# A change to a kernel

A Trainium2 kernel in raw Bass. Each change is traced through the code before it is run; then its result is given, and at the end why.

## The inputs

From the reference program:

~~~python
D_MODEL = 1024
BATCH = 1
SEQ = 256
DEPTH = 1
DEC_BATCH = 8
DEC_SEQ = 1
PAST_LEN = 2048
PAGE_SIZE = 128
D_RNN = D_MODEL
RNN_HEADS = 16
RNN_BLOCK = D_RNN // RNN_HEADS
CONV_W = 4
RG_C = 8.0
SSD_EXPAND = 2
D_INNER = SSD_EXPAND * D_MODEL
SSD_HEAD_DIM = 64
SSD_HEADS = D_INNER // SSD_HEAD_DIM
SSD_GROUPS = 4
HEADS_PER_GROUP = SSD_HEADS // SSD_GROUPS
D_STATE = 128
SSD_CONV_DIM = D_INNER + 2 * SSD_GROUPS * D_STATE
CHUNK = 128
N_EXPERTS = 32
TOP_K = 4
D_EXPERT = D_MODEL
SWIGLU_LIMIT = 7.0
SWIGLU_ALPHA = 1.702
EXPERT_BLOCK = 128
EPS = 1e-6
IN_SPLITS = (D_RNN,
             2 * D_RNN,
             2 * D_RNN + D_INNER,
             2 * D_RNN + D_INNER + SSD_CONV_DIM,
             2 * D_RNN + D_INNER + SSD_CONV_DIM + SSD_HEADS,
             2 * D_RNN + D_INNER + SSD_CONV_DIM + SSD_HEADS + D_MODEL)
N_IN = IN_SPLITS[-1] + D_MODEL
kernel_name = 'hybrid_rglru_ssd_moe_step'
~~~

The reference program's inputs, by name, type and shape:

~~~text
x_prompt: float32 [1, 256, 1024]
x_sample: float32 [8, 1, 1024]
state_lru_conv: float32 [1, 8, 3, 1024]
state_lru_h: float32 [1, 8, 1024]
state_ssd_conv: float32 [1, 8, 3, 3072]
state_ssd: float32 [1, 8, 32, 64, 128]
norm_mix: float32 [1, 1024]
w_in: float32 [1, 1024, 9248]
conv_lru_w: float32 [1, 4, 1024]
conv_lru_b: float32 [1, 1024]
w_rg: float32 [1, 16, 64, 64]
b_rg: float32 [1, 16, 64]
w_ig: float32 [1, 16, 64, 64]
b_ig: float32 [1, 16, 64]
lam: float32 [1, 1024]
w_proj_a: float32 [1, 1024, 1024]
conv_ssd_w: float32 [1, 4, 3072]
conv_ssd_b: float32 [1, 3072]
dt_bias: float32 [1, 32]
a_log: float32 [1, 32]
d_skip: float32 [1, 32]
ssd_norm: float32 [1, 2048]
w_proj_b: float32 [1, 2048, 1024]
w_out: float32 [1, 1024, 1024]
norm_ffn: float32 [1, 1024]
w_router: float32 [1, 1024, 32]
b_router: float32 [1, 32]
w_gate_up: float32 [1, 32, 1024, 2048]
b_gate_up: float32 [1, 32, 2048]
w_down: float32 [1, 32, 1024, 1024]
b_down: float32 [1, 32, 1024]
norm_final: float32 [1024]
~~~

## The kernel

This version passes the check below. Parts that the changes do not touch are left out, as marked.

~~~python
from contextlib import ExitStack
import concourse.bass as bass
from concourse import mybir
from concourse.alu_op_type import AluOpType as ALU
ACT = mybir.ActivationFunctionType
F32 = mybir.dt.float32
U32 = mybir.dt.uint32
I32 = mybir.dt.int32
AXX = mybir.AxisListType.X
P = 128
D = 1024
KT = D // P
TP = 256
TS = 8
# ... lines 15 to 20 left out
HEADS, HD, GROUPS, NS = 32, 64, 4, 128
HPG = HEADS // GROUPS
E, TOPK, SLOTS = 32, 4, 64
# ... lines 24 to 32 left out
FILLED = sum(map(len, FILL))
SLOT = 2048
# ... lines 35 to 39 left out
QUAD = 4 * SLOTS
# ... lines 41 to 44 left out
def build(nc, a):
    with ExitStack() as ctx:
        def sb(name, shape, dt=F32):
            return ctx.enter_context(nc.sbuf_tensor(name, shape, dt))
        def sem(name):
            return ctx.enter_context(nc.semaphore(name))
        ring = sb("ring", [P, NSLOT * SLOT])
        pc_t = sb("plain_conv", [P, (NPLAIN + NCONV) * NT])
        plain_t, conv_t = pc_t[:, 0:NPLAIN * NT], pc_t[:, NPLAIN * NT:(NPLAIN + NCONV) * NT]
        xT_t = sb("xT", [P, KT * NT])
        exn_t = sb("exn", [P, SLOT + KT * NT])
        ex_t, xnT_t = exn_t[:, 0:SLOT], exn_t[:, SLOT:SLOT + KT * NT]
        ident = sb("ident", [P, P])
        ones = sb("ones", [P, P])
        before = sb("before", [P, P])
        cmask = sb("cmask", [P, P])
        slot_no = sb("slot_no", [P, (MAXP + 1) * SLOTS])
        cvec = sb("cvec", [P, CW + 1, NCONV])
        vec = sb("vec", [P, 88])
        rstd_t = sb("rstd", [P, 4 * NT])
# ... lines 65 to 70 stand in the diff
        ex = ex_t[0:HEADS, 0:P].rearrange("p (h c) -> p h c", c=P // HEADS)
        stream = [ring[:, s * SLOT:(s + 1) * SLOT] for s in range(NSLOT)]
        wide = [ring[:, s * WIDE:(s + 1) * WIDE] for s in range(6)]
        wide += [exn_t[:, 0:WIDE], pc_t[:, NPLAIN * NT - SLOT:NPLAIN * NT + SLOT]]
        A0 = 4 * SLOT
        def arena(start, size):
            return ring[:, A0 + start:A0 + start + size]
        cin = arena(0, NCONV * CIN).rearrange("p (t n) -> p t n", n=CIN)
        T0 = NCONV * CIN
        x_sq = [arena(T0, D), arena(T0 + D, D), arena(T0 + 2 * D, D)]
        x_diag = arena(T0 + 3 * D, 3 * P).rearrange("p (t n) -> p t n", n=P)
        rows_c = arena(T0 + 3 * D + 3 * P, P)
        ssq0, rms0 = small[:, 136:139], small[:, 140:143]
# ... lines 84 to 93 left out
        lt = [small[:, 8 * i:8 * i + 8] for i in range(5)]
        h0T = small[:, 64:128].rearrange("p (t b) -> p t b", b=TS)
        dsk = small[:, 128:130]
# ... lines 97 to 108 left out
        tok = small[:, 384:512].rearrange("p (w h) -> p w h", w=4)
        last = small[:, 512:576].rearrange("p (c h) -> p c h", c=2)
        wdec = small[:, 576:672].rearrange("p (w h) -> p w h", w=3)
        tmp_s = small[:, 192:384]
# ... lines 113 to 126 left out
        x_s = small[:, 256:384].rearrange("p (l b) -> p l b", b=TS)
        xds = small[:, 256:384].rearrange("p (t b) -> p t b", b=TS)
        ys = small[:, 0:128].rearrange("p (t b) -> p t b", b=TS)
# ... lines 130 to 133 left out
        pick = plain_t[:, 6656:6656 + 3 * QUAD].rearrange("p (t w s) -> p t w s", t=3, w=4)
        u_tok = conv_t[:, SLOT:SLOT + 3 * D].rearrange("p (t d) -> p t d", t=3)
        rows_out = u_tok
# ... lines 137 to 151 left out
        slot_of = scratch(3, E + 2)
# ... lines 153 to 164 left out
        def xt_at(u, c, n):
            return xt_halves[u][c // 4][:, QUAD * (c % 4):QUAD * (c % 4) + n]
        w_router = plain_t[:, 3 * D:3 * D + KT * E].rearrange("p (k e) -> p k e", k=KT)
        b_router = small[:, 672:704]
        n_ffn_x = small[:, 704:712]
        column_of = small[:, 712:728].rearrange("p (g c) -> p g c", g=GROUPS)
        eps_col = small[:, 728:729]
        row_of = arena(6144, GROUPS * P).rearrange("p (g c) -> p g c", g=GROUPS)[0:GROUPS]
        y_rms = rstd[0:GROUPS, 0, :]
        ROWS = (P, P, TS)
# ... lines 175 to 178 left out
        ps = [ctx.enter_context(nc.psum_tensor(f"bank{i}", [P, 512], F32)) for i in range(8)]
# ... lines 180 to 200 left out
                nc.tensor.wait_ge(emptied[who], nth[prev] + 1)
            return bank(name)
        def take_bank(eng, name):
            eng.wait_ge(filled, index[name] + 1)
            return bank(name)
        names = """a_ready scale_ready y_half y_half_copied ac_stored acc2_emptied acc_emptied acc_ready bc_stored bias_loaded cdec_exp
            cdec_ready comb_emptied comb_filled consts_set conv_done conv_step da_exp dec_exp dec_in diag_ready
            dskip_loaded dskip_spread dt_exp dt_z ex_set fin_filled fin_rms final_loaded half0_landed half1_landed fs_stored0 fs_stored1
            g1_ready ga_ready gated_ready gates_exp gates_in gates_loaded gates_set gates_zeroed gu_emptied h_ready
            ha_ready heads_loaded hist_loaded hist_stored hl_stored ht_filled ht_ready ident_set lam_abs lam_exp
            m_ready mark_ready merged_ready out_ready outer_ready passes_ready pg_filled pg_marked pg_ready pgt_ready
            pick_e_ready pick_ready sum_half rms_ready router_loaded sg_ready silu_done smp_ready sq_sum sqrt_done
# ... lines 213 to 219 stand in the diff
        m_spread, c_spread = [sem(f"m_spread{i}") for i in range(2)], [sem(f"c_spread{i}") for i in range(2)]
        x_loaded = [sem(f"x_loaded{t}") for t in range(3)]
        bc_landed = [sem(f"bc_landed{i}") for i in range(2)]
        w_landed = [sem(f"w_landed{i}") for i in range(MSLOT)]
        p_comb = ps[6:8]
        p_u = [[ps[2], ps[6]], [ps[3], ps[7]], [ps[4], ps[0]]]
        u_junk = [[plain_t[:, o:o + 512] for o in pair] for pair in ((512, 1536), (1024, 2048), (2560, 4608))]
        p_logits, p_rank0, p_rank12, p_total = ps[5], ps[1], ps[2], ps[1]
        p_first = [[ps[3], ps[4]], [ps[5], ps[6]], [ps[2], ps[2]], [ps[3], ps[3]]]
        p_xt, p_y, p_ht, p_pg = ps[0:4], ps[4:6], ps[6], ps[7]
        p_rows = [ps[0:2], ps[2:4], ps[6:8]]
        p_gu = [ps[0:2], ps[2:4]]
# ... lines 232 to 240 left out
        def mm(out, w, x, start, stop):
            return nc.tensor.matmul(out, w, x, start=start, stop=stop)
        block = ctx.enter_context(nc.Block())
        @block.sync
        def _(sp):
# ... lines 246 to 292 left out
            for w, k in ((a["w_proj_a"], KT), (a["w_proj_b"], 2 * KT), (a["w_out"], KT)):
                width = SLOT // k
                wv = w[0].rearrange("(k p) c -> p k c", p=P)
                for c in range(D // width):
# ... lines 297 to 302 left out
                    if k == 2 * KT and c == 4:
                        sp.wait_ge(S["yz_ready"], GROUPS + 1)
# ... lines 305 to 325 left out
            def load_pair(i, r, j, first=0, final=False):
                for c in range(first, CHUNKS):
# ... lines 328 to 335 left out
            load_pair(0, 0, 0, first=MSLOT)
            sp.dma_start(n_final, a["norm_final"].rearrange("(o d) -> o d", o=1).to_broadcast([P, D])).then_inc(S["final_loaded"], 16)
# ... lines 338 to 345 left out
            with sp.If(n_passes > 1):
# ... lines 347 to 360 left out
        def _(pool):
            link = linker(pool, pool_step)
            nc.gpsimd.memset(ones[:, :], 1.0)
            link(nc.gpsimd.memset(ident[:, :], 0.0))
            nc.gpsimd.affine_select(out=ident[:, :], in_=ident[:, :], compare_op=ALU.not_equal, fill=1.0,
# ... lines 366 to 388 left out
            def outer_product(i):
                nc.gpsimd.tensor_tensor(outer[0], bc[0][:, i, 0].unsqueeze(1).to_broadcast([P, 16, NS]),
                                        x_s[:, :, i].unsqueeze(2).to_broadcast([P, 16, NS]), ALU.mult).then_inc(S["outer_ready"], 1)
# ... lines 392 to 397 left out
            def spread(dst, c, g, landed):
                nc.gpsimd.dma_start(dst, ac_dram[HPG * g:HPG * g + HPG, CHUNK * c:CHUNK * c + CHUNK].unsqueeze(0)
                                    .to_broadcast([P, HPG, CHUNK])).then_inc(landed, 16)
            def load_bc(half):
                for g in range(GROUPS):
                    src = bc_dram[4 * half:4 * half + 4, :].rearrange("b (w g n) -> g b w n", w=2, g=GROUPS)[g]
                    nc.gpsimd.dma_start(bc[half][32 * g:32 * g + 32], src.unsqueeze(0).to_broadcast([32, 4, 2, NS])).then_inc(bc_landed[half], 16)
# ... lines 405 to 458 left out
        def _(act):
            act.dma_start(x_rows[:, 1, :], a["x_prompt"][0, P:2 * P, :]).then_inc(x_loaded[1], 16)
            rows = [("conv_ssd_w", 0, 96, "o j (t c) -> (o j t) c"), ("conv_ssd_b", 96, 24, "o (t c) -> (o t) c")]
            for name, r, n, pat in rows:
                act.dma_start(rows_a[r:r + n, :], a[name].rearrange(pat, c=P)).then_inc(S["vec_loaded"], 16)
            rows = [("conv_lru_w", 0, 32, "o j (t c) -> (o j t) c"), ("conv_lru_b", 32, 8, "o (t c) -> (o t) c"),
                    ("norm_ffn", 80, 8, "o (t c) -> (o t) c"), ("norm_mix", 88, 8, "o (t c) -> (o t) c")]
            for name, r, n, pat in rows:
# ... lines 467 to 472 left out
            def take_x(ks):
                for k in ks:
                    b = take_bank(act, f"x{k}")
                    nc.scalar.copy(xT[:, k, :], b[:, 0:NT]).then_inc(emptied["s"], 1)
# ... lines 477 to 480 left out
            def take_tiles(first, end):
                for t in range(first, end):
                    act.wait_ge(S["acc_ready"], t + 1)
                    if t < NCONV:
                        nc.scalar.copy(cin[:, t, HIST:HIST + TP], ps[t % 2][:, 0:TP])
                        nc.scalar.copy(cin[:, t, S_IN + HIST * TS:CIN], ps[t % 2][:, TP:NT]).then_inc(S["acc_emptied"], 1)
                    elif t < NCONV + NPLAIN:
                        to = t - NCONV if t < 56 else (t - 56 + GB if t < 64 else t - 64 + GA)
                        nc.scalar.copy(plain[:, to, :], ps[t % 2][:, 0:NT]).then_inc(S["acc_emptied"], 1)
                    else:
                        nc.scalar.copy(xnT[:, t - NCONV - NPLAIN, :], ps[t % 2][:, 0:NT]).then_inc(S["acc_emptied"], 1)
# ... lines 492 to 507 left out
            for q in range(8):
                b = take_bank(act, f"ho{q}")
                nc.scalar.copy(hist_out[0:35, 512 * q:512 * q + 512], b[0:35, :]).then_inc(emptied["s"], 1)
# ... lines 511 to 518 left out
            for c in range(2):
                b = take_bank(act, f"bt{c}")
                nc.scalar.copy(b_tok[:, c].rearrange("p g n -> p (g n)"), b[:, :]).then_inc(emptied["s"], 1)
            for c in range(2):
                b = take_bank(act, f"cb{c}")
                nc.scalar.copy(cb[:, c].rearrange("p g n -> p (g n)"), b[:, :]).then_inc(emptied["s"], 1)
            for w in range(2):
                b = take_bank(act, f"bc{w}")
                nc.scalar.copy(bc_rows[0:TS, 512 * w:512 * w + 512], b[0:TS, :]).then_inc(emptied["s"], 1)
# ... lines 528 to 551 left out
            for q in range(2):
                b = take_bank(act, f"hl{q}")
                nc.scalar.copy(h_out_t[0:9, 512 * q:512 * q + 512], b[0:9, :]).then_inc(emptied["s"], 1)
# ... lines 555 to 557 left out
            for g in range(GROUPS):
# ... lines 559 to 561 left out
                nc.scalar.copy(s0T[:, 512 * g:512 * g + 512], b[:, :]).then_inc(emptied["s"], 1)
# ... lines 563 to 565 left out
                nc.scalar.copy(fin_st[:, g % 2].rearrange("p t n -> p (t n)"), b[:, :]).then_inc(emptied["s"], 1)
# ... lines 567 to 603 left out
            first = 48 + FILLED
            take_tiles(first, first + 2)
            outer_product(4)
            take_tiles(first + 2, first + 3)
            act.wait_ge(bc_landed[1], 64)
            outer_product(5)
            take_tiles(first + 3, first + 5)
            outer_product(6)
            take_tiles(first + 5, first + 7)
            outer_product(7)
            take_tiles(first + 7, first + 8)
            act.wait_ge(S["acc_emptied"], 56)
            nc.scalar.activation(plain[:, Z:Z + 16, :], plain[:, Z:Z + 16, :], ACT.Silu).then_inc(S["z_silu"], 1)
            take_tiles(first + 8, first + 9)
            def square_gated(tiles, cols, n):
                act.wait_ge(S["yz_ready"], n)
                nc.scalar.activation(plain[:, Z + tiles[0]:Z + tiles[1], cols], yT[:, tiles[0]:tiles[1], cols], ACT.Square).then_inc(S["ysq_ready"], 1)
            for g in range(GROUPS):
                square_gated((4 * g, 4 * g + 4), slice(0, TP), g + 1)
                if g % 2:
                    take_tiles(first + 9 + g // 2, first + 10 + g // 2)
            take_tiles(first + 11, 74)
            square_gated((0, 16), slice(TP, NT), GROUPS + 1)
# ... lines 627 to 635 left out
            act.dma_start(b_router, a["b_router"].to_broadcast([P, E])).then_inc(S["router_loaded"], 16)
# ... lines 637 to 640 left out
            def square_u(t, h):
                act.wait_ge(S["u_filled"], 3 * h + t + 1)
                nc.scalar.activation(u_junk[t][h][0:ROWS[t], :], p_u[t][h][0:ROWS[t], :], ACT.Square,
                                     accum_out=ssq_h[0:ROWS[t], t, h:h + 1]).then_inc(S["usq_ready"], 1)
            def root_u(t):
                act.wait_ge(S["part_ready"], t + 1)
                act.wait_ge(S["usq_ready"], 4 + t)
                nc.scalar.activation(ssq[0:ROWS[t], t:t + 1], ssq_h[0:ROWS[t], t, 1:2], ACT.Sqrt, bias=ssq_p[0:ROWS[t], t:t + 1],
# ... lines 649 to 654 left out
            for h in range(2):
                for t, n in enumerate(ROWS):
                    act.wait_ge(S["rstd_ready"], t + 1)
                    nc.scalar.activation(u_tok[0:n, t, 512 * h:512 * h + 512], p_u[t][h][0:n, :], ACT.Copy,
                                         scale=rstd_u[0:n, t:t + 1]).then_inc(S["u_taken"], 1)
            def take_xt(g, u, b, banks, split=False):
                act.wait_ge(S["xt_filled"], 4 * g + b + 1)
                for c in (2 * b, 2 * b + 1):
                    o = 0 if split else QUAD * (c % 2)
                    ins = nc.scalar.activation(xt_at(u, c, QUAD), banks[c % 2][:, o:o + QUAD], ACT.Copy, scale=n_ffn_x[:, c:c + 1])
# ... lines 665 to 668 left out
            def take_hidden(m, w):
                act.wait_ge(S["ht_filled"], m + 1)
                nc.scalar.copy(ht[:, w].rearrange("p c s -> p (c s)"), p_ht[:, :]).then_inc(S["ht_ready"], 1)
            def take_gathered(g, u, b):
                take_xt(g, u, b, [p_xt[b % 2]] * 2)
            act.wait_ge(S["nffx_loaded"], 16)
            for b in range(2):
                take_xt(0, 0, b, p_first[b], True)
            act.wait_ge(S["gates_in"], 3)
            for t, n in enumerate(ROWS):
                ins = nc.scalar.activation(gates[0:n, t, :], gates[0:n, t, :], ACT.Exp)
            ins.then_inc(S["gates_exp"], 1)
            act.wait_ge(S["comb_emptied"], 2)
            act.wait_ge(S["bias_loaded"], 80)
            nc.scalar.copy(y_out[:, 0:1], y_out[:, 0:1]).then_inc(S["y_copied"], 1)
            act.wait_ge(S["passes_ready"], 1)
            n_passes = act.value_load(passes[0:1, 0:1], min_val=1, max_val=MAXP)
            def take_pair(p, quad, u, r, final=False, first=False):
                i = PAIRS * p + 2 * quad + r
                g = QUADS * p + quad + 1
                if first:
                    take_xt(g - 1, u, 2, p_first[2])
                    with act.If(p < 1):
# ... lines 692 to 697 stand in the diff
                nc.scalar.copy(pgt, p_pg[:, 0:NT]).then_inc(S["pgt_ready"], 1)
                squash(2 * i + 1)
                if not (final and r):
                    if not final:
                        take_gathered(g, 1 - u, 2 * r)
                    take_hidden(2 * i + 1, 1)
                    if not final:
                        take_gathered(g, 1 - u, 2 * r + 1)
                    act.wait_ge(S["w_used"], CHUNKS * i + CHUNKS)
                    for h in range(2):
                        ins = nc.scalar.copy(y_out[:, 512 * h:512 * h + 512], p_y[h][:, :])
                    ins.then_inc(S["y_copied"], 1)
# ... lines 710 to 713 left out
                nc.scalar.copy(y_out[:, 0:512], p_y[0][:, :]).then_inc(S["y_half_copied"], 1)
            with act.Fori(0, n_passes) as p:
                with act.If(p > 0):
                    for b in range(2):
                        take_xt(QUADS * p, 0, b, p_first[b], True)
                take_pair(p, 0, 0, 0, first=True)
# ... lines 720 to 726 left out
            def square_rows(t, h):
                n = ROWS[t]
# ... lines 729 to 731 left out
            def root_rows(t):
                n = ROWS[t]
# ... lines 734 to 746 left out
        def _(pe):
            pe.wait_ge(S["ident_set"], 1)
            def turn(out, src, k):
                return nc.tensor.transpose(out, src, ident[0:k, 0:k])
            def keep_clock(n):
                for _ in range(n):
                    mm(ps[1][:, 0:P], ident[:, :], ident[:, :], True, True)
# ... lines 754 to 756 left out
            def turn_x(ks):
                for k in ks:
                    b = open_bank(f"x{k}")
                    for t, n in enumerate(ROWS):
# ... lines 761 to 769 left out
            for t, n in enumerate(ROWS):
                pe.wait_ge(S["x_diag"], t + 1)
                ins = mm(b[:, P * t:P * t + n], ones[0:n, :], x_diag[0:n, t, 0:n], True, True)
# ... lines 773 to 775 left out
            def in_tile(g, t):
# ... lines 777 to 779 left out
                first = isinstance(g, int) and g == t == 0
                if not first:
                    pe.wait_ge(S["acc_emptied"], 8 * g + t - 1)
                for k in range(KT):
                    w = stream[slot][:, 256 * k + P * m:256 * k + P * m + P]
                    if first:
                        pe.wait_ge(S["xn_ready"], k + 1)
                    ins = mm(ps[m][:, 0:NT], w, xnT[:, k, :], k == 0, k == KT - 1)
# ... lines 788 to 813 left out
            for k in range(KT):
                ins = mm(b[0:HEADS, 0:NT], wdt[:, k, :], xnT[:, k, :], k == 0, k == KT - 1)
# ... lines 816 to 821 left out
            mm(b[:, 128:192], ones[0:HEADS, :], diag, True, True).then_inc(filled, 1)
# ... lines 823 to 840 left out
            for c in range(2):
                b = open_bank(f"cb{c}")
                for g in range(GROUPS):
                    w = slice(CHUNK * c, CHUNK * c + CHUNK)
                    ins = mm(b[:, P * g:P * g + P], conv[:, BT + g, w], conv[:, CT + g, w], True, True)
# ... lines 846 to 849 left out
            mm(b[:, 0:TS], w, dtT[:, TP:NT], True, True)
            mm(b[:, TS:2 * TS], w, acT[:, TP:NT], True, True).then_inc(filled, 1)
# ... lines 852 to 858 left out
            for t in range(KT):
                for w, n in enumerate(("rg", "ig")):
                    b = open_bank(f"{n}{t}")
                    mm(b[:, 0:NT], gw[:, w, t, :], conv[:, LX + t, :], True, True).then_inc(filled, 1)
# ... lines 863 to 869 left out
            for g in range(GROUPS):
# ... lines 871 to 873 left out
                mm(b[:, :], b_tok[:, 0, g, :], xw[g % 2][:, 0].rearrange("p h q -> p (h q)"), True, True).then_inc(filled, 1)
                b = open_bank(f"fs{g}")
                for j in range(4):
                    for c in range(2):
                        ins = mm(b[:, P * j:P * j + P], xw[g % 2][:, 1 + c, 2 * j:2 * j + 2, :].rearrange("p h q -> p (h q)"),
                                 b_tok[:, c, g, :], c == 0, c == 1)
                ins.then_inc(filled, 1)
            def ssd(c):
                for g in range(GROUPS):
# ... lines 883 to 889 left out
                    for h in range(HPG):
                        out = b[64 * (h % 2):64 * (h % 2) + 64, P * (h // 2):P * (h // 2) + P]
                        ins = mm(out, xd[:, c, HPG * g + h, :], m_dec[i % 2][:, h, :], True, c == 0)
                        if c == 1:
                            ins = mm(out, s0T[:, HD * (HPG * g + h):HD * (HPG * g + h) + HD], c_dec[g % 2][:, h, :], False, True)
# ... lines 895 to 899 left out
            def project(g0, k_tiles, x_of, tiles0, first=0, end=8, ready=None):
                per = 16 // k_tiles
                for t in range(first, end):
                    c, m = t // per, t % per
                    s, n = c % 4, tiles0 + t
                    if m == 0:
                        pe.wait_ge(landed[s], 16 * (g0 + c // 4) + 16)
                    if n < 10:
                        pe.wait_ge(S["acc_emptied"], 72 + n - 1)
                    else:
                        pe.wait_ge(S["acc2_emptied"], n - 9)
                    for k in range(k_tiles):
                        if t == 0 and ready:
                            pe.wait_ge(*ready(k))
                        width = SLOT // k_tiles
                        w = stream[s][:, width * k + P * m:width * k + P * m + P]
                        ins = mm(ps[n % 2][:, 0:NT], w, x_of(k), k == 0, k == k_tiles - 1)
# ... lines 917 to 930 stand in the diff
                mm(b[:, 0:NT], row_of[:, g, :], y_rms, True, True).then_inc(filled, 1)
            project(10, 16, lambda k: yT[:, k, :], 8, ready=lambda k: (emptied["v"], nth[f"gb{k // 4}"] + 1) if k % 4 == 3 else (S["y_final"], 3 * (k // 4) + k % 4 + 1))
            def add_zeros(start, stop):
                return mm(p_logits[:, 0:3 * E], cmask[0:1, :], cmask[0:1, 0:3 * E], start, stop)
            def logits_step(k):
                pe.wait_ge(S["acc2_emptied"], KT + k + 1)
                for t, n in enumerate(ROWS):
                    mm(p_logits[0:n, E * t:E * t + E], xT[:, k, P * t:P * t + n], w_router[:, k, :], False, False)
                if k == KT - 1:
                    add_zeros(False, True).then_inc(S["logits_filled"], 1)
            def turn_u(t, h, js):
                n = ROWS[t]
                for j in js:
# ... lines 944 to 946 left out
            def keep_busy(bank, n):
                for _ in range(n):
                    mm(bank[:, 256:256 + P], ident[:, :], ident[:, :], True, True)
# ... lines 950 to 969 left out
            mm(p_rank0[:, 0:E], before[:, :], mark[:, 0, :], True, True).then_inc(S["rank0_filled"], 1)
            pe.wait_ge(S["bias_loaded"], 80)
            pe.wait_ge(S["comb_emptied"], 2)
            pe.wait_ge(S["u_taken"], 2)
            keep_busy(p_first[0][0], 4)
            pe.wait_ge(S["mark_ready"], 2)
            mm(p_rank12[:, 0:E], ones[:, :], mark[:, 0, :], True, False)
            mm(p_rank12[:, 0:E], before[:, :], mark[:, 1, :], False, True)
            mm(p_rank12[0:TS, E:2 * E], ones[:, 0:TS], mark[:, 0, :], True, False)
            mm(p_rank12[0:TS, E:2 * E], ones[:, 0:TS], mark[:, 1, :], False, False)
            mm(p_rank12[0:TS, E:2 * E], before[0:TS, 0:TS], mark[0:TS, 2, :], False, True).then_inc(S["rank12_filled"], 1)
            pe.wait_ge(S["rank0_taken"], 1)
            mm(p_total[:, 0:E], ones[:, :], mark[:, 0, :], True, False).then_inc(S["fin_filled"], 5)
# ... lines 983 to 997 stand in the diff
            for t in range(3):
                pe.wait_ge(S["pick0_ready"], t + 1)
                for c in range(4):
                    first_part(c, t)
            pe.wait_ge(S["passes_ready"], 1)
            n_passes = pe.value_load(passes[0:1, 0:1], min_val=1, max_val=MAXP)
            pe.wait_ge(S["u_taken"], 6)
            def turn_hidden(m):
                pe.wait_ge(S["ha_ready"], m + 1)
                cols = ha.rearrange("p (i s) -> p s i", s=4)
                for c in range(4):
                    ins = turn(p_ht[:, P * c:P * c + P], cols[:, c, :], P)
                ins.then_inc(S["ht_filled"], 1)
            def combine(i, c):
                pe.wait_ge(S["comb_emptied"], KT * i + c + 1)
                mm(p_comb[c % 2][:, 0:NT], y_out[:, P * c:P * c + P], pgt, True, True).then_inc(S["comb_filled"], 1)
            def turn_rest(t):
                n = ROWS[t]
                for h in range(2):
                    for c in range(4):
                        mm(p_rows[t][h][0:n, P * c:P * c + P], xT[:, 4 * h + c, P * t:P * t + n], ident[:, :], c == 0, False)
            def add_last(t, h):
                n = ROWS[t]
                mm(p_rows[t][h][0:n, :], pgt[:, P * t:P * t + n], y_out[:, 512 * h:512 * h + 512], False, True).then_inc(S["fin_filled"], 1)
            def pair(p, quad, u, r, final=False, first=False):
# ... lines 1023 to 1033 left out
                def bias(x):
                    for n in range(4):
                        mm(p_gu[x][n // 2][SLOTS * (n % 2):SLOTS * (n % 2) + SLOTS, :],
                           pick_e[E * n:E * n + E, x, :], e_bias[E * n:E * n + E, :], True, False)
                def gate_up(x, kk):
                    w = arrived(4 * x + kk)
                    for k in (2 * kk, 2 * kk + 1):
                        for n in range(4):
                            o = 2 * D * (k % 2) + 512 * n
                            ins = mm(p_gu[x][n // 2][SLOTS * (n % 2):SLOTS * (n % 2) + SLOTS, :],
                                     xt_at(u, k, QUAD)[:, PAIR * r + SLOTS * x:PAIR * r + SLOTS * x + SLOTS],
# ... lines 1045 to 1054 left out
                def down_part(w, x, kk, c, h):
                    return mm(p_y[h][SLOTS * x:SLOTS * x + SLOTS, :], ht[:, x, c, SLOTS * kk:SLOTS * kk + SLOTS],
# ... lines 1057 to 1080 left out
                if not first:
                    pe.wait_ge(S["xt_ready"], filled_by_now)
                bias(0)
                for kk in range(4):
                    if first:
                        pe.wait_ge(S["xt_ready"], 4 * g + kk + 1)
                    gate_up(0, kk)
                    if first and kk < 2:
                        for c in (4 + 2 * kk, 5 + 2 * kk):
                            gather(p_first[2 + kk][0], c)
                    if first and kk == 1:
                        with pe.If(p < 1):
                            pe.wait_ge(S["gates_set"], 3)
# ... lines 1094 to 1102 stand in the diff
                    elif kk >= 2:
                        for c in range(3 * kk - 6, 3 * kk - 3):
                            combine(i, c)
                bias(1)
                for kk in range(4):
                    gate_up(1, kk)
                    if first and kk == 0:
                        combine(i, 6)
                        combine(i, 7)
                    if kk == 1:
                        pe.wait_ge(S["comb_emptied"], KT * i + KT + 2)
                        turn_hidden(2 * i)
                    if kk == 2:
                        pe.wait_ge(S["pg_ready"], i + 1)
                        for t, n in enumerate(ROWS):
                            ins = turn(p_pg[:, P * t:P * t + n], pg[0:n, t].rearrange("p w s -> p (w s)"), n)
                        ins.then_inc(S["pg_filled"], 1)
# ... lines 1120 to 1130 stand in the diff
                    turn_hidden(2 * i + 1)
                    pe.wait_ge(S["gu_emptied"], 2 * i + 2)
                    turn_rest(1)
                else:
                    pe.wait_ge(S["ht_ready"], 2 * i + 1)
                    turn_hidden(2 * i + 1)
                pe.wait_ge(S["ht_ready"], 2 * i + 2)
                if final and r:
                    pe.wait_ge(S["pgt_ready"], i + 2)
                    turn_rest(2)
                down(0)
                if final and r:
                    down_last()
                else:
                    down(1)
            with pe.Fori(0, n_passes) as p:
                with pe.If(p > 0):
# ... lines 1148 to 1152 left out
                pair(p, 0, 0, 0, first=True)
                pair(p, 0, 0, 1)
                with pe.Fori(0, QUADS // 2 - 1) as q:
                    for u in range(2):
                        for r in range(ROUND):
                            pair(p, 2 * q + 1 + u, 1 - u, r)
                for r in range(ROUND):
                    pair(p, QUADS - 1, 1, r, True)
        @block.vector
        def _(dve):
            link = linker(dve, dve_step)
            V = nc.vector
            def done(name, ins):
                ins.then_inc(S[name], 1)
            V.memset(cin[:, :, 0:HIST], 0.0)
# ... lines 1168 to 1174 stand in the diff
            dve.wait_ge(x_loaded[2], 16)
            link(V.tensor_tensor_reduce(x_sq[2][0:TS, :], x_rows[0:TS, 2, :], x_rows[0:TS, 2, :], 1.0, 0.0, ALU.mult, ALU.add,
                                        ssq0[0:TS, 2:3]))
            dve.wait_ge(S["sq0_ready"], 1)
            done("x_var", V.tensor_scalar(rms0, ssq0, 1.0 / D, EPS, ALU.mult, ALU.add))
            dve.wait_ge(S["rms_ready"], 1)
            link(V.reciprocal(rms0, rms0))
            for t in range(3):
                done("x_diag", V.tensor_scalar(x_diag[:, t, :], ident[:, :], rms0[:, t:t + 1], None, ALU.mult))
            b = take_bank(dve, "vec")
            done("vec_set", V.tensor_copy(vec[:, 0:56], b[:, 168:224]))
            V.tensor_copy(cvec[:, :, 0:24], b[:, 0:120].rearrange("p (j t) -> p j t", j=5))
            V.tensor_copy(cvec[:, :, 24:32], b[:, 128:168].rearrange("p (j t) -> p j t", j=5)).then_inc(emptied["v"], 1)
# ... lines 1188 to 1196 left out
            done("dskip_spread", V.tensor_copy(rows_c[0:16, :].rearrange("t (h j) -> t h j", h=2),
                                               dsk[0:16, :].unsqueeze(2).to_broadcast([16, 2, HD])))
# ... lines 1199 to 1212 left out
            done("ex_set", V.tensor_copy(ex, ident[0:HEADS, 0:HEADS].unsqueeze(2).to_broadcast([HEADS, HEADS, P // HEADS])))
# ... lines 1214 to 1237 left out
            def convolve_samples(t0, n):
                o = conv[:, t0:t0 + n, TP:NT]
                tmp = tmp_s[:, 0:n * TS].rearrange("p (t b) -> p t b", b=TS)
                def tap(j):
                    return cvec[:, j, t0:t0 + n].unsqueeze(2).to_broadcast([P, n, TS])
# ... lines 1243 to 1261 left out
            for c in range(2):
                w = slice(CHUNK * c, CHUNK * c + CHUNK)
                link(V.tensor_tensor_scan(acT[:, w], ones[0:HEADS, 0:CHUNK], daT[:, w], 0.0, ALU.mult, ALU.add))
            link(V.tensor_copy(acT[:, TP:NT], daT[:, TP:NT]))
            for c in range(2):
                last_c = CHUNK * c + CHUNK - 1
                ins = V.tensor_scalar(diag[:, HEADS * c:HEADS * c + HEADS], ident[0:HEADS, 0:HEADS], acT[:, last_c:last_c + 1], None, ALU.mult)
# ... lines 1269 to 1281 left out
            for c in range(2):
                for g in range(GROUPS):
                    b = take_bank(dve, f"xs{c}{g}")
                    hs = slice(HPG * g, HPG * g + HPG)
                    V.tensor_tensor(xd[:, c, hs, :], b[:, :].rearrange("p (h q) -> p h q", q=HD),
                                    tok[:, c, hs].unsqueeze(2).to_broadcast([P, HPG, HD]), ALU.mult).then_inc(emptied["v"], 1)
# ... lines 1288 to 1292 left out
            done("smp_ready", V.tensor_tensor(x_s, x_s, dt_s.unsqueeze(1).to_broadcast([P, 16, TS]), ALU.mult))
# ... lines 1294 to 1324 left out
            for g in range(GROUPS):
                hs = slice(HPG * g, HPG * g + HPG)
                if g > 1:
                    dve.wait_ge(filled, index[f"fs{g - 2}"] + 1)
                for w, c in ((0, 0), (1, 0), (2, 1)):
                    ins = V.tensor_tensor(xw[g % 2][:, w], xd[:, c, hs, :], wdec[:, w, hs].unsqueeze(2).to_broadcast([P, HPG, HD]), ALU.mult)
                done("xw_ready", ins)
            def ssd(c):
# ... lines 1333 to 1341 left out
                for g in range(GROUPS):
                    i = GROUPS * c + g
                    if c == 1:
                        dve.wait_ge(S["cdec_exp"], g + 1)
                        cw = conv[:, CT + g, CHUNK:TP].unsqueeze(1).to_broadcast([P, HPG, CHUNK])
# ... lines 1347 to 1349 left out
                        dve.wait_ge(emptied["s"], nth["cb1"] + 1)
                    done("m_ready", V.tensor_tensor(m_dec[i % 2], m_dec[i % 2], cb[:, c, g, :].unsqueeze(1).to_broadcast([P, HPG, CHUNK]), ALU.mult))
                    if g + 1 < GROUPS:
                        differences(g + 1)
                    if i == 4:
                        step_state(1)
                    b = take_bank(dve, f"y{c}{g}")
                    for j in range(4):
                        t = 4 * g + j
                        w = slice(CHUNK * c, CHUNK * c + CHUNK)
                        ins = V.scalar_tensor_tensor(out=yT[:, t, w], in0=conv[:, XS + t, w], scalar=dskip[:, t:t + 1],
                                                     in1=b[:, P * j:P * j + P], op0=ALU.mult, op1=ALU.add)
                    ins.then_inc(emptied["v"], 1)
# ... lines 1363 to 1369 stand in the diff
            def gate_tiles(tiles, cols):
                w = slice(*tiles)
                done("yz_ready", V.tensor_tensor(yT[:, w, cols], yT[:, w, cols], plain[:, Z + tiles[0]:Z + tiles[1], cols], ALU.mult))
            def sum_group(g):
                t = Z + 4 * g
                dve.wait_ge(S["ysq_ready"], g + 1)
                done("ypair_ready", V.tensor_tensor(plain[:, t:t + 2, 0:TP], plain[:, t:t + 2, 0:TP], plain[:, t + 2:t + 4, 0:TP], ALU.add))
                dve.wait_ge(S["ypair_ready"], g + 1)
                done("ysum_ready", V.tensor_tensor(rstd[:, g, 0:TP], plain[:, t, 0:TP], plain[:, t + 1, 0:TP], ALU.add))
            for g in range(GROUPS):
                gate_tiles((4 * g, 4 * g + 4), slice(0, TP))
            dve.wait_ge(S["ys_out"], 16)
            for g in range(GROUPS):
                sum_group(g)
            dve.wait_ge(S["ys_back"], 16)
            link(V.tensor_tensor(xds, xs_s, dskip.unsqueeze(2).to_broadcast([P, 16, TS]), ALU.mult))
            link(V.tensor_tensor(yT[:, :, TP:NT], xds, ys, ALU.add))
            gate_tiles((0, 16), slice(TP, NT))
            dve.wait_ge(S["ysq_ready"], GROUPS + 1)
            done("ysum_ready", V.tensor_reduce(rstd[:, :, TP:NT], plain[:, Z:Z + 16, TP:NT].rearrange("p (g t) n -> p g n t", g=GROUPS), AXX, ALU.add))
            dve.wait_ge(S["yz_ready"], GROUPS + 1)
            dve.wait_ge(emptied["s"], nth["gn"] + 1)
            done("yr_ready", V.reciprocal(y_rms, y_rms))
# ... lines 1393 to 1408 left out
            def pick_tokens(p, quad):
                ins = V.tensor_tensor(pick, slot_no[:, bass.ds(SLOTS * p, SLOTS)].unsqueeze(1).unsqueeze(1).to_broadcast([P, 3, 4, SLOTS]),
                                      slot_of[:, :, bass.ds(4 * quad, 4)].unsqueeze(3).to_broadcast([P, 3, 4, SLOTS]), ALU.is_equal)
                done("pick_ready", ins)
            def pick_experts(j):
                done("pick_e_ready", V.tensor_copy(pick_e, one_of[:, bass.ds(2 * j, 2)].unsqueeze(2).to_broadcast([P, 2, SLOTS])))
# ... lines 1415 to 1417 left out
            done("wr_scaled", V.tensor_tensor(w_router, w_router, n_ffn.unsqueeze(2).to_broadcast([P, KT, E]), ALU.mult))
            V.memset(slot_of, 0.0)
            V.memset(top_i, 0)
            V.memset(gates_e, 0.0)
            V.tensor_tensor(one_of[:, 0:E], ident[:, 0:E], ident[:, E:2 * E], ALU.add)
            V.tensor_tensor(tmp_e, ident[:, 2 * E:3 * E], ident[:, 3 * E:4 * E], ALU.add)
# ... lines 1424 to 1429 left out
            for t in range(KT):
                dve.wait_ge(S["acc_ready"], 88 + t + 1)
                V.tensor_tensor(xT[:, t, :], xT[:, t, :], ps[t % 2][:, 0:NT], ALU.add).then_inc(S["acc2_emptied"], 1)
                if t == KT - 2:
                    for w, n in enumerate(ROWS):
                        dve.wait_ge(S["usq_ready"], w + 1)
                        done("part_ready", V.tensor_scalar(ssq_p[0:n, w:w + 1], ssq_h[0:n, w, 0:1], 1.0 / D, EPS, ALU.mult, ALU.add))
            def token_logits(t):
                n = ROWS[t]
# ... lines 1439 to 1445 left out
            def mark_tokens(t0, n):
                w = slice(t0, t0 + n)
                link(V.tensor_copy(top_f[:, w, :], top_i[:, w, 0:TOPK]))
                link(V.tensor_tensor(hot[:, w], e_no[:, :].unsqueeze(1).unsqueeze(1).to_broadcast([P, n, TOPK, E]),
                                     top_f[:, w, :].unsqueeze(3).to_broadcast([P, n, TOPK, E]), ALU.is_equal))
                done("mark_ready", V.tensor_reduce(mark[:, w, :], hot[:, w].rearrange("p t k e -> p t e k"), AXX, ALU.add))
            def place_tokens(t, rank):
                n = ROWS[t]
                return V.scalar_tensor_tensor(out=slot_of[0:n, t, 0:E], in0=rank, scalar=1.0, in1=mark[0:n, t, :], op0=ALU.add, op1=ALU.mult)
            def pick_first(t):
                done("pick0_ready", V.tensor_tensor(pick[:, t], slot_no[:, 0:SLOTS].unsqueeze(1).to_broadcast([P, 4, SLOTS]),
                                                    slot_of[:, t, 0:4].unsqueeze(2).to_broadcast([P, 4, SLOTS]), ALU.is_equal))
# ... lines 1458 to 1474 left out
            link(V.tensor_reduce(most, p_total[:, 0:E], AXX, ALU.max))
            link(V.tensor_scalar(steps_f, slot_no[:, 0:MAXP * SLOTS:SLOTS], most, None, ALU.is_le))
            link(V.tensor_reduce(passes_f, steps_f, AXX, ALU.add))
            done("passes_ready", V.tensor_copy(passes, passes_f))
            for t, n in enumerate(ROWS):
                done("gates_in", V.tensor_scalar(gates[0:n, t, :], logits[0:n, t, :], top[0:n, t, 0:1], None, ALU.subtract))
            dve.wait_ge(S["gates_exp"], 1)
            for t, n in enumerate(ROWS):
                ins = V.tensor_tensor_reduce(tmp_g[0:n, t, :], gates[0:n, t, :], mark[0:n, t, :], 1.0, 0.0, ALU.mult, ALU.add, gate_sum[0:n, t:t + 1])
            link(ins)
            for t, n in enumerate(ROWS):
                ins = V.reciprocal(gate_sum[0:n, t:t + 1], gate_sum[0:n, t:t + 1])
# ... lines 1487 to 1492 stand in the diff
            def swiglu(i, x):
                m = 2 * i + x
                dve.wait_ge(S["w_used"], CHUNKS * i + 4 * (x + 1))
                V.tensor_scalar(g1, p_gu[x][0][:, :], 7.0, None, ALU.min).then_inc(S["g1_ready"], 1)
                V.tensor_scalar(u1, p_gu[x][1][:, :], 7.0, -7.0, ALU.min, ALU.max).then_inc(S["gu_emptied"], 1)
                dve.wait_ge(S["gu_emptied"], m + 1)
                V.scalar_tensor_tensor(out=u1, in0=u1, scalar=1.0, in1=g1, op0=ALU.add, op1=ALU.mult).then_inc(S["ug_ready"], 1)
                dve.wait_ge(S["ug_ready"], m + 1)
                dve.wait_ge(S["sg_ready"], m + 1)
                V.tensor_tensor(ha, u1, sg, ALU.mult).then_inc(S["ha_ready"], 1)
            n_passes = dve.value_load(passes[0:1, 0:1], min_val=1, max_val=MAXP)
            with dve.Fori(0, n_passes) as p:
                def work(quad, r, final=False):
                    j = ROUND * quad + r
# ... lines 1507 to 1512 stand in the diff
                                                      slot_of[:, :, bass.ds(2 * j, 2)].unsqueeze(3).to_broadcast([P, 3, 2, SLOTS]), ALU.is_equal))
                    dve.wait_ge(S["pg_marked"], i + 1)
                    done("pg_ready", V.tensor_tensor(pg, pg, gates_e[:, :, bass.ds(2 * j, 2)].unsqueeze(3).to_broadcast([P, 3, 2, SLOTS]), ALU.mult))
                    for c in range(KT):
                        accumulate(i, c)
                    swiglu(i, 0)
                    swiglu(i, 1)
                    pick_experts(0 if final and r else j + 1)
                    if final and r:
                        dve.wait_ge(S["w_used"], CHUNKS * i + CHUNKS)
                        done("y_copied", V.tensor_copy(y_out[:, 512:D], p_y[1][:, :]))
                with dve.Fori(0, QUADS - 1) as q:
# ... lines 1525 to 1528 left out
            def half_sum(t):
                n = ROWS[t]
                dve.wait_ge(S["sq_sum"], (1, 2, 5)[t])
                done("sum_half", V.tensor_scalar(ssq_p[0:n, t:t + 1], ssq_h[0:n, t, 0:1], 1.0 / D, EPS, ALU.mult, ALU.add))
            def scale_rows(t):
                n = ROWS[t]
# ... lines 1535 to 1537 left out
                for h in range(2):
                    w = slice(512 * h, 512 * h + 512)
# ... lines 1540 to 1571 left out
~~~

## The check

Each version is built for the chip and then run in the instruction-level simulator with its race detector on. The run must end, and the outputs must be finite and agree with the reference within bounds. A version can fail by a data race, a semaphore race, a deadlock, NaN or inf, wrong values, a read of memory that it has not written, or a refusal by the build. The simulator fills memory that was never written with NaN and refuses most reads of bytes that still belong to an earlier tile.

## Change 1, to the kernel above

~~~diff
--- before.py
+++ after.py
@@ -65,6 +65,7 @@
         small = sb("small", [P, 736])
         e_no = sb("e_no", [P, E])
         hv = sb("hv", [HEADS, 64])
+        repeat = sb("repeat", [TS, P])
         plain = plain_t[:, :].rearrange("p (t n) -> p t n", n=NT)
         conv = conv_t[:, :].rearrange("p (t n) -> p t n", n=NT)
         xT, xnT = (v[:, :].rearrange("p (k n) -> p k n", n=NT) for v in (xT_t, xnT_t))
@@ -213,7 +214,7 @@
             sq0_ready ssq0_set st_done u_ready u_filled u_taken usq_ready part_ready urms_ready rstd_ready ug_ready vec_loaded vec_set w_used wdec_exp wdec_in wr_scaled logits_filled rank0_filled rank0_taken rank12_filled total_filled
             pick0_ready nffx_loaded
             x_var x_diag xs_back xs_out xn_ready xt_filled xt_ready xw_ready y_copied y_final y_step y_stored ys_back ys_out
-            ysq_ready ysum_ready ypair_ready columns_set rows_set yr_ready yz_ready z_silu""".split()
+            ysq_ready ysum_ready ypair_ready spread_set rep_filled rep_taken slots_taken yr_ready yz_ready z_silu""".split()
         S = {name: sem(name) for name in names}
         st_loaded, st_stored = [sem(f"st_loaded{i}") for i in range(4)], [sem(f"st_stored{i}") for i in range(4)]
         place = [(2, 1), (0, 1), (1, 1), (0, 2), (2, 2), (3, 1), (1, 2), (0, 3)]
@@ -692,6 +693,10 @@
                         act.wait_ge(S["pg_filled"], 1)
                         nc.scalar.copy(pgt[0:E, :], p_pg[0:E, 0:NT]).then_inc(S["pgt_ready"], 1)
                     take_xt(g - 1, u, 3, p_first[3])
+                    with act.If(p < 1):
+                        act.wait_ge(S["rep_filled"], 2)
+                        for h in range(2):
+                            nc.scalar.copy(u_tok[:, 2, 512 * h:512 * h + 512], p_y[h][:, :]).then_inc(S["rep_taken"], 1)
                 squash(2 * i)
                 take_hidden(2 * i, 0)
                 act.wait_ge(S["pg_filled"], i + 2)
@@ -917,14 +922,14 @@
                     ins.then_inc(S["acc_ready"], 1)
             pe.wait_ge(S["gated_ready"], 1)
             project(9, KT, lambda k: plain[:, GATE + k, :], 0, 0, 5)
-            pe.wait_ge(S["columns_set"], 1)
+            pe.wait_ge(S["spread_set"], 1)
             b = open_bank("gn")
             pe.wait_ge(S["ysum_ready"], GROUPS + 1)
             for g in range(GROUPS):
                 ins = mm(b[0:GROUPS, 0:NT], column_of[:, g, :], rstd[:, g, :], g == 0, g == GROUPS - 1)
             ins.then_inc(filled, 1)
             project(9, KT, lambda k: plain[:, GATE + k, :], 0, 5, 8)
-            pe.wait_ge(S["rows_set"], 1)
+            pe.wait_ge(S["spread_set"], 2)
             pe.wait_ge(S["yr_ready"], 1)
             for g in range(GROUPS):
                 b = open_bank(f"gb{g}")
@@ -983,15 +988,29 @@
             mm(p_total[:, 0:E], ones[:, :], mark[:, 1, :], False, False)
             mm(p_total[:, 0:E], ones[0:TS, :], mark[0:TS, 2, :], False, True).then_inc(S["total_filled"], 1)
             u_cols = u_tok.rearrange("p t (k i s) -> p t k s i", i=P, s=2)
-            def gather_part(out, c, t):
-                return mm(out, u_cols[0:ROWS[t], t, c // 2, c % 2, :], pick[0:ROWS[t], t].rearrange("p w s -> p (w s)"), t == 0, t == 2)
+            def gather_part(out, c, t, start, stop, row=0):
+                rows = slice(row, row + TS) if t == 2 else slice(0, P)
+                return mm(out, u_cols[rows, t, c // 2, c % 2, :], pick[rows, t].rearrange("p w s -> p (w s)"), start, stop)
             def gather(out, c):
                 for t in range(3):
-                    ins = gather_part(out[:, QUAD * (c % 2):QUAD * (c % 2) + QUAD], c, t)
+                    ins = gather_part(out[:, QUAD * (c % 2):QUAD * (c % 2) + QUAD], c, t, t == 0, t == 2)
                 if c % 2:
                     ins.then_inc(S["xt_filled"], 1)
+            def gather_samples(c0):
+                for c in (c0, c0 + 2):
+                    gather_part(p_xt[c % 4 // 2][:, QUAD * (c % 2):QUAD * (c % 2) + QUAD], c, 2, True, False, 32 * (c % 4 // 2))
+            def gather_prompt(c):
+                for t in range(2):
+                    ins = gather_part(p_xt[c % 4 // 2][:, QUAD * (c % 2):QUAD * (c % 2) + QUAD], c, t, False, t == 1)
+                if c % 2:
+                    ins.then_inc(S["xt_filled"], 1)
+            def repeat_samples():
+                mm(p_ht[:, 0:E], repeat[:, :], slot_of[0:TS, 2, 0:E], True, True).then_inc(S["rep_filled"], 1)
+                for h in range(2):
+                    ins = mm(p_y[h][:, :], repeat[:, :], u_tok[0:TS, 2, 512 * h:512 * h + 512], True, True)
+                ins.then_inc(S["rep_filled"], 1)
             def first_part(c, t):
-                ins = gather_part(p_first[c // 2][c % 2][:, 0:QUAD], c, t)
+                ins = gather_part(p_first[c // 2][c % 2][:, 0:QUAD], c, t, t == 0, t == 2)
                 if t == 2 and c % 2:
                     ins.then_inc(S["xt_filled"], 1)
             pe.wait_ge(S["u_taken"], 4)
@@ -1094,9 +1113,12 @@
                             for t, n in enumerate(ROWS):
                                 ins = turn(p_pg[0:E, P * t:P * t + n], gates_e[0:n, t, :], n)
                             ins.then_inc(S["pg_filled"], 1)
+                            repeat_samples()
                     if kk == (2 if first else 0):
                         pe.wait_ge(S["y_copied"], i + 1)
                         pe.wait_ge(S["pgt_ready"], i + 1)
+                        if first:
+                            pe.wait_ge(S["slots_taken"], 1)
                     if not first:
                         combine(i, 2 * kk)
                         combine(i, 2 * kk + 1)
@@ -1120,11 +1142,16 @@
                 pe.wait_ge(S["gu_emptied"], 2 * i + 1)
                 if not final:
                     pe.wait_ge(S["pick_ready"], g + 1)
-                    for c in range(3):
-                        gather(p_xt[c // 2], 4 * r + c)
+                    if first:
+                        pe.wait_ge(S["rep_taken"], 2)
+                    gather_samples(4 * r)
+                    gather_prompt(4 * r)
+                    gather_prompt(4 * r + 2)
+                    gather_samples(4 * r + 1)
+                    gather_prompt(4 * r + 1)
                     pe.wait_ge(S["ht_ready"], 2 * i + 1)
                     turn_hidden(2 * i + 1)
-                    gather(p_xt[1], 4 * r + 3)
+                    gather_prompt(4 * r + 3)
                 elif r:
                     turn_rest(0)
                     pe.wait_ge(S["ht_ready"], 2 * i + 1)
@@ -1168,7 +1195,7 @@
             done("ssq0_set", V.memset(ssq0, 1.0))
             V.memset(eps_col, EPS)
             link(V.memset(column_of, 0.0))
-            done("columns_set", V.memset(small[:, 712:728:GROUPS + 1], 1.0))
+            done("spread_set", V.memset(small[:, 712:728:GROUPS + 1], 1.0))
             dve.wait_ge(S["ssq0_set"], 1)
             dve.wait_ge(x_loaded[0], 16)
             V.tensor_tensor_reduce(x_sq[0], x_rows[:, 0, :], x_rows[:, 0, :], 1.0, 0.0, ALU.mult, ALU.add, ssq0[:, 0:1])
@@ -1363,7 +1390,8 @@
             dve.wait_ge(filled, index["fs3"] + 1)
             ssd(0)
             ssd(1)
-            done("rows_set", V.tensor_copy(row_of, ident[0:GROUPS, 0:GROUPS].unsqueeze(2).to_broadcast([GROUPS, GROUPS, P])))
+            V.tensor_copy(repeat.rearrange("p (r q) -> p r q", q=TS), ident[0:TS, 0:TS].unsqueeze(1).to_broadcast([TS, P // TS, TS]))
+            done("spread_set", V.tensor_copy(row_of, ident[0:GROUPS, 0:GROUPS].unsqueeze(2).to_broadcast([GROUPS, GROUPS, P])))
             for i in range(2, TS):
                 step_state(i)
             dve.wait_ge(S["z_silu"], 1)
@@ -1487,6 +1515,8 @@
             link(ins)
             for t, n in enumerate(ROWS):
                 done("gates_set", V.tensor_scalar(gates_e[0:n, t, :], tmp_g[0:n, t, :], gate_sum[0:n, t:t + 1], None, ALU.mult))
+            dve.wait_ge(S["rep_filled"], 1)
+            done("slots_taken", V.tensor_copy(slot_of[:, 2, 0:E], p_ht[:, 0:E]))
             def accumulate(i, c):
                 dve.wait_ge(S["comb_filled"], KT * i + c + 1)
                 done("comb_emptied", V.tensor_tensor(xT[:, c, :], xT[:, c, :], p_comb[c % 2][:, 0:NT], ALU.add))
@@ -1507,6 +1537,7 @@
                     i = PAIRS * p + j
                     if r == 0:
                         dve.wait_ge(S["xt_filled"], 4 * (QUADS * p + quad) + 4)
+                        dve.wait_ge(S["slots_taken"], 1)
                         pick_tokens(p + 1 if final else p, 0 if final else quad + 1)
                     dve.wait_ge(S["pg_filled"], i + 1)
                     done("pg_marked", V.tensor_tensor(pg, slot_no[:, bass.ds(SLOTS * p, SLOTS)].unsqueeze(1).unsqueeze(1).to_broadcast([P, 3, 2, SLOTS]),
~~~

### Trace

1. Hunks in order.
- H1: new SBUF tensor `repeat` [8, 128].
- H2: semaphores `columns_set` and `rows_set` merge into `spread_set`; `rep_filled`, `rep_taken`, `slots_taken` are new.
- H3: ACT, first pair, `p < 1`: waits `rep_filled` 2, copies `p_y[h]` (banks 4, 5) into `u_tok[:, 2, ...]` on 128 partitions, `rep_taken` +1 twice.
- H4: PE waits `spread_set` 1 and 2.
- H5: `gather_part` gains start, stop, row; new `gather_samples`, `gather_prompt` on `p_xt[0]`, `p_xt[1]` (banks 0, 1); `repeat_samples` writes `p_ht` (bank 6) and `p_y`.
- H6: PE calls `repeat_samples()` at first, kk == 1, `p < 1`; waits `slots_taken` 1 at kk == 2.
- H7: PE gather order changed; wait `rep_taken` 2 if first.
- H8: DVE memset increments `spread_set`.
- H9: DVE fills `repeat`; the `row_of` copy increments `spread_set`.
- H10: DVE waits `rep_filled` 1, copies bank 6 into `slot_of[:, 2, 0:E]`, `slots_taken` +1.
- H11: DVE waits `slots_taken` 1 before `pick_tokens`.

2. `spread_set`. Both increments come from DVE, whose queue the Trainium skill, "PSUM — Partial Sum Buffer", gives as strict FIFO. Count 1 is the memset, count 2 the `row_of` copy. Who writes `repeat` before PE reads it? The copy just ahead of the `row_of` copy, without an increment of its own; PE's `wait_ge(S["spread_set"], 2)` and later waits on DVE results lie before `repeat_samples`. `repeat[k, 8r+q] = ident[k, q]`, all 8 x 128 elements written. Partition m of a product receives sample m % 8.

3. Accumulation flags in the reordered gathers, r = 0. QUAD = 256.
- `gather_samples(0)`: c=0 to bank 0 columns 0:256, rows 0:8, start; c=2 to bank 1 columns 0:256, rows 32:40, start.
- `gather_prompt(0)`, `(2)`: add t=0, 1 and stop.
- `gather_samples(1)`: c=1 bank 0 columns 256:512, c=3 bank 1 columns 256:512, start.
- `gather_prompt(1)`, then `(3)`.
Does a second start clear the bits of an open group? Each bank's first group has stopped before its second start; only bits are cleared, data stay. For r = 1, c = 4..7 give `c % 4 // 2` = 0, 0, 1, 1, the same banks that `take_gathered(g, 1 - u, b)` reads through `p_xt[b % 2]` with b = 2, 3. `xt_filled` rises at c=1 then c=3, as before. Values agree once rows 32:40 hold the samples.

4. Row tiles. The c=0 and c=2 sample matmuls use rows 0 and 32 and go to different banks. `u_cols[32:40]` and `pick[32:40]` both start at partition 32, a legal tile start. The next question is bank 1. The sequence is: c=0 samples (bank 0, row 0), c=2 samples (bank 1, row 32), c=0 prompt twice (bank 0, 128 rows), c=2 prompt (bank 1). A 128-row matmul uses all row groups and is another tiling mode; two full matmuls into bank 0 sit between. In the second half, `gather_prompt(2)` ends in bank 1 with 128 rows, then c=1 row 0 goes to bank 0 and c=3 row 32 to bank 1. The PSUM page names the collision for different row tiles of one tiling mode in one bank. Among the 8-row matmuls, bank 0 gets only row 0 and bank 1 only row 32. In the first pair, `gather(p_first[3][0], c)` with row 0 uses bank 3. `repeat_samples` uses row 0 for banks 6, 4, 5. No pair of different row tiles among these 8-row matmuls shares a bank nearby.

5. Bank 1 is now written earlier? Before, c=0, 1, 2 ran behind `gu_emptied` 2i+1, which covers `p_gu[0]` = banks 0 and 1; c=2 already wrote bank 1 there. The earlier ACT reads of these banks precede `bias(0)` through `xt_ready`, and in the very first pair through `u_taken` 6. Nothing new is exposed.

6. `repeat_samples` write to bank 6. Bank 6 is `p_first[1][1]`, `p_u[0][1]` and `p_comb[0]`. ACT's read of `p_first[1]` is b=1, covered by `pe.wait_ge(S["xt_ready"], 4 * g + kk + 1)` at kk=1, value 2. `p_u[0][1]` is covered by `u_taken` 6. `comb_emptied` 2 was waited earlier. The next writer is `combine(i, 0)` at kk == 2, behind `slots_taken` 1. That wait closes the DVE read of bank 6.

7. Banks 4 and 5. `p_first[0][1]` = bank 4 and `p_first[1][0]` = bank 5, read by ACT at b = 0, 1, covered by `xt_ready` 2. Bank 5 is also `p_logits`, read by DVE for `gates_in`; PE waits `gates_set` 3 first, which follows by way of `gates_exp`. The next writers are the `down` matmuls, after `rep_taken` 2 in PE program order. ACT waits `rep_filled` 2, attached to the last matmul; matmuls complete in order per "TensorE: Matmul & The Clock Gate".

8. ACT overwrites `u_tok[:, 2, :]`. Readers: `first_part` and the kk=0 and kk=1 gathers, all issued before `repeat_samples` (the gather at `kk < 2` is printed above the `pe.If`), and `repeat_samples` itself. `rep_filled` 2 covers all. Later gathers follow `rep_taken` 2. Rows 0:8 are rewritten with the same values, an fp32 product with a one-hot matrix. `rows_out` aliases `u_tok` only at the end. The gathers at the start of later passes use row 0, unchanged in value.

9. `slot_of[:, 2, 0:E]`. PE reads rows 0:8 after `pick0_ready` 3, which follows their write. DVE's overwrite waits `rep_filled` 1, on that very matmul. Earlier DVE reader `pick_first(2)` is complete through the same chain. `pick_tokens` waits `slots_taken` 1, and the `pg_marked` instruction follows in `work(0, 0)`. Do replicated rows corrupt the combine? `pg[:, 2]` rows 8 onward become ones times `gates_e`, memset to 0, and the transpose reads `pg[0:n, t]` with n = 8. Columns E:E+2 keep their zeros. `pick[32:40, 2]` from `pick_tokens` now holds the sample marks.

10. Deadlock. DVE blocks on `rep_filled` 1 after `gates_set`. PE reaches `repeat_samples` needing `passes_ready`, `xt_ready` 2, weights, `gates_set` 3; these precede the block. `bias(0)` needs `pick_e`; its first `pick_experts` and PE's wait stand in left-out lines. The increments meeting `comb_emptied` 2 are also left out; the printed PE wait on it comes before `rank12`, so before DVE's `passes_ready`, hence ahead of the block. ACT waits `rep_filled` 2 after `take_xt` b=3, which releases `xt_ready` 4 for kk=3; PE increments `rep_filled` at kk=1. `y_copied` 1 and `pgt_ready` 1 come earlier on ACT. No cycle. The one-time counts remain met for p > 0.

11. Semaphore waits. `rep_filled` 1 and 2 come from in-order matmuls; `rep_taken` is waited at its full 2; `slots_taken` has one increment. Net two more semaphores; the total cannot be formed from the printed lines. SBUF grows 512 bytes per partition; the total cannot be formed either.

12. Weighing. No printed line yields a fault. The riskiest new access is the write of bank 6 by `repeat_samples` and its DVE read, closed by `xt_ready` 2 before and `pe.wait_ge(S["slots_taken"], 1)` after; next are the row-32 matmuls, kept to bank 1. The forecast is a pass.

Verdict before the run: it passes the check (chance of passing: 70 in 100).

### Result

The version passed the check. It also gave the right result on a Trainium2 chip.

## Why change 1 passed

A near version failed with a data race:

~~~text
PsumBankConflict: PSUM bank conflict (core 0): Activation READ(bank7) and the earlier PE WRITE(bank7) both use PSUM bank 7, partitions 0-31, and nothing orders them: the earlier instruction is PE instruction #1302 and engine Activation is only synchronized with PE instructions through #1301.
Prior Instruction I-3551 :  PE Matmult out=[dt.float32@bank7_set+320:[[512, 128], [1, 32]]] in=[dt.float32@plain_conv_set+17126:[[19008, 8], [1, 32]], dt.float32@repeat_set:[[128, 8], [1, 128]]] start_tensor_calc=True stop_tensor_calc=True tile_size=(32, 128) tile_position=(0, 0) 
[cut]
~~~

From that version to this one:

~~~diff
--- before.py
+++ after.py
@@ -695,5 +695,5 @@
                     take_xt(g - 1, u, 3, p_first[3])
                     with act.If(p < 1):
-                        act.wait_ge(S["rep_filled"], 1)
+                        act.wait_ge(S["rep_filled"], 2)
                         for h in range(2):
                             nc.scalar.copy(u_tok[:, 2, 512 * h:512 * h + 512], p_y[h][:, :]).then_inc(S["rep_taken"], 1)
@@ -999,5 +999,5 @@
             def gather_samples(c0):
                 for c in (c0, c0 + 2):
-                    gather_part(p_xt[c % 4 // 2][:, QUAD * (c % 2):QUAD * (c % 2) + QUAD], c, 2, True, False, 32 * (c % 4))
+                    gather_part(p_xt[c % 4 // 2][:, QUAD * (c % 2):QUAD * (c % 2) + QUAD], c, 2, True, False, 32 * (c % 4 // 2))
             def gather_prompt(c):
                 for t in range(2):
@@ -1006,5 +1006,5 @@
                     ins.then_inc(S["xt_filled"], 1)
             def repeat_samples():
-                mm(p_pg[:, 320:320 + E], repeat[:, :], slot_of[0:TS, 2, 0:E], True, True)
+                mm(p_ht[:, 0:E], repeat[:, :], slot_of[0:TS, 2, 0:E], True, True).then_inc(S["rep_filled"], 1)
                 for h in range(2):
                     ins = mm(p_y[h][:, :], repeat[:, :], u_tok[0:TS, 2, 512 * h:512 * h + 512], True, True)
@@ -1517,5 +1517,5 @@
                 done("gates_set", V.tensor_scalar(gates_e[0:n, t, :], tmp_g[0:n, t, :], gate_sum[0:n, t:t + 1], None, ALU.mult))
             dve.wait_ge(S["rep_filled"], 1)
-            done("slots_taken", V.tensor_copy(slot_of[:, 2, 0:E], p_pg[:, 320:320 + E]))
+            done("slots_taken", V.tensor_copy(slot_of[:, 2, 0:E], p_ht[:, 0:E]))
             def accumulate(i, c):
                 dve.wait_ge(S["comb_filled"], KT * i + c + 1)
~~~

The easiest place to break is the PSUM bank that receives the replicated `slot_of` rows. `repeat_samples()` runs on PE directly behind the transposes into `p_pg` that end in `ins.then_inc(S["pg_filled"], 1)`. That increment releases ACT's `nc.scalar.copy(pgt[0:E, :], p_pg[0:E, 0:NT])`, a read of bank 7 on partitions 0-31.

The near version wrote `mm(p_pg[:, 320:320 + E], ...)` into that same bank. The message prints this matmul (`bank7_set+320`, `repeat_set`) as PE instruction #1302, with Activation synchronized only through #1301; the instruction just ahead of it in the code is the last transpose, which carries the `pg_filled` increment, and partitions 0-31 are those of the `pgt` copy, so that copy is the read, although the cut message does not print it. Columns 320 to 351 lie beyond the 264 that ACT reads (TP + TS), which does not help: the Trainium skill, "PSUM — Partial Sum Buffer", states that two engines in one bank and quadrant collide even at different addresses. Message and page agree on this rule.

This version writes `p_ht[:, 0:E]`, bank 6, so bank 7 has no PE write during ACT's read. Bank 6 is ordered on each side by the code: ACT's read of `p_first[1][1]` is waited for by `pe.wait_ge(S["xt_ready"], 4 * g + kk + 1)` at kk = 1; the matmul carries its own `rep_filled` increment, met by `dve.wait_ge(S["rep_filled"], 1)`; and `combine` into `p_comb[0]` follows `pe.wait_ge(S["slots_taken"], 1)`. ACT's copies out of `p_y` wait for `rep_filled` 2, the last matmul.

The trace in hindsight. Steps 6 and 9 decided it: they closed bank 6 before the write (`xt_ready` 2), at the DVE read (`rep_filled` 1) and before `combine` (`slots_taken` 1). Step 7 is wrong in one point: the `gates_in` instruction reads `logits`, not `p_logits`, and `first_part` has already written bank 5 as `p_first[1][0]` before `repeat_samples`; the order that step 7 finds for banks 4 and 5 through `xt_ready` 2 stands. Step 4's "bank 1 only row 32" holds for the gathers alone: the last `p_total` matmul writes bank 1 from rows 0:8, and PE's wait for `passes_ready`, which DVE raises after its wait for `total_filled`, orders that write before them. The trace did not note that the neighbouring bank 7 is under ACT's read at that moment, which is the reason bank 6 matters. Steps 6 and 7 took the `xt_ready` increments and PE's `g` from left-out lines. Step 10 rested on left-out lines for `pick_experts` and the increments meeting `comb_emptied` 2, step 9 on them for the order of the `slot_of` write and `pick0_ready` 3, and step 11 left the semaphore and SBUF totals open. The pass settles the build and the absence of a deadlock; the chip run gave right values with the row-32 matmuls of step 4.

To carry over. When a change adds a matmul into spare columns of a PSUM bank, list the ScalarE and VectorE reads of that bank which an earlier PE increment has already released; disjoint columns in the same bank and quadrant give no protection.
